# A change to a kernel

A Trainium2 kernel in Tile. Each change is traced through the code before it is run; then its result is given, and at the end why.

## The inputs

From the reference program:

~~~python
D_MODEL = 2048
BATCH = 1
SEQ = 512
DEPTH = 1
DEC_BATCH = 8
DEC_SEQ = 8
PAST_LEN = 2048
PAGE_SIZE = 128
ATT_HEADS = 8
ATT_HEAD_DIM = 128
ATT_WIDTH = ATT_HEADS * ATT_HEAD_DIM
DILATED_PATTERNS = ((128, 1), (512, 4), (2048, 16))
ATT_WINDOW_MAX = 2048
ATT_BLOCK = 128
ATT_SCALE = ATT_HEAD_DIM ** -0.5
N_REL_BUCKETS = 32
REL_MAX_DIST = 2048
SSM_WIDTH = 512
SSM_GROUP = 16
SSM_GROUPS = SSM_WIDTH // SSM_GROUP
SSM_STATE = 64
SGU_WIDTH = 512
SGU_HEADS = 4
SGU_HEAD_DIM = SGU_WIDTH // SGU_HEADS
SGU_CHUNK = 128
MIX_WIDTH = ATT_WIDTH + SSM_WIDTH + SGU_WIDTH
IN_COLS = 3 * ATT_WIDTH + SSM_WIDTH + 2 * SGU_WIDTH
FFN_HIDDEN = -((-8 * D_MODEL) // (3 * 256)) * 256
EPS = 1e-6
NEG_INF = -1e30
kernel_name = 'hybrid_dilated_s5_gmlp_decoder_step'
_first_inputs = setup_inputs
_narrow_inputs = setup_inputs
~~~

The reference program's inputs, by name, type and shape:

~~~text
x_prompt: float32 [1, 512, 2048]
x_sample: float32 [8, 8, 2048]
cache_attn_k: float32 [1, 8, 2048, 8, 128]
cache_attn_v: float32 [1, 8, 2048, 8, 128]
state_ssm_re: float32 [1, 8, 32, 64]
state_ssm_im: float32 [1, 8, 32, 64]
rel_bias: float32 [32, 8]
w_in: float32 [1, 2048, 4608]
w_out: float32 [1, 2048, 2048]
g_pre_mix: float32 [1, 2048]
g_post_mix: float32 [1, 2048]
g_mix_out: float32 [1, 2048]
ssm_lam_re: float32 [1, 32, 64]
ssm_lam_im: float32 [1, 32, 64]
ssm_log_step: float32 [1, 32]
ssm_b_re: float32 [1, 32, 64, 16]
ssm_b_im: float32 [1, 32, 64, 16]
ssm_c_re: float32 [1, 32, 16, 64]
ssm_c_im: float32 [1, 32, 16, 64]
ssm_d: float32 [1, 512]
ssm_w_glu: float32 [1, 512, 512]
ssm_b_glu: float32 [1, 512]
sgu_g: float32 [1, 512]
sgu_w: float32 [1, 4, 128, 128]
sgu_b: float32 [1, 4, 128]
g_pre_ffn: float32 [1, 2048]
g_post_ffn: float32 [1, 2048]
w_gate: float32 [1, 2048, 5632]
w_up: float32 [1, 2048, 5632]
w_down: float32 [1, 5632, 2048]
~~~

## The kernel

This version passes the check below. Parts that the changes do not touch are left out, as marked.

~~~python
import math
from contextlib import ExitStack
import numpy as np
import concourse.bass as bass
import concourse.tile as tile
from concourse import mybir
F32 = mybir.dt.float32
F32R = mybir.dt.float32r
I32 = mybir.dt.int32
AF = mybir.ActivationFunctionType
ALU = mybir.AluOpType
AX = mybir.AxisListType
PSUM = bass.MemoryType.PSUM
DRAM = bass.MemoryType.DRAM
P = 128
T = 576
HT = 288
NP_ = 512
EPS = 1e-6
ATT_SCALE = 128 ** -0.5
NEG = -1e30
FLOW = 3.0e38
NHID = 44
# ... lines 24 to 33 stand in the diff
    @property
    def t(self):
        return self.clk["PE"]
    def span(self, ap):
        name, dims = ap.tensor.name, list(ap.ap)
        lo = ap.offset
        if bass.MemoryType.DRAM not in str(ap.space):
            lo = lo % dims[0][0] if len(dims) > 1 and dims[0][0] > 0 else lo
            dims = dims[1:]
        return name, lo, lo + sum((n - 1) * abs(st) for st, n in dims) + 1
    def ready(self, ap, eng=None):
        name, lo, hi = self.span(ap)
        r = 0.0
        for a, b, e, w in self.writes.get(name, ()):
# ... lines 48 to 61 stand in the diff
            l.append((lo, hi, end, eng))
            self.writes[name] = l[-48:]
        if self.hold:
            self.end = max(self.end, end)
        return end
    def add(self, gen):
        s = [gen, self.t, False]
        self.streams.append(s)
        return s
    def _advance(self, s):
        self.end = 0.0
# ... lines 73 to 78 left out
        s[1] = self.end + 250.0
    def _pass(self):
        moved = False
        for s in list(self.streams):
            if s[2] or s[1] > self.t:
                continue
            if self.clk["DVE"] > self.t + 3000 or self.clk["ACT"] > self.t + 3000:
                continue
            c = sum(self.clk.values())
            self._advance(s)
            moved = moved or s[2] or sum(self.clk.values()) != c
# ... lines 90 to 94 left out
    def until(self, cond):
        n = 0
        while not cond():
            if not self._pass():
                n += 1
                assert n < 200000
                self.clk["PE"] += 100.0
    def drain(self, s=None):
        self.until((lambda: not self.streams) if s is None else (lambda: s[2]))
class Eng:
    def __init__(self, drv, eng, kind):
        self.drv, self.eng, self.kind = drv, eng, kind
    def __getattr__(self, fn):
        f = getattr(self.eng, fn)
        drv, kind = self.drv, self.kind
        def call(*args, **kw):
            r = f(*args, **kw)
            aps = [a for a in list(args) + list(kw.values()) if isinstance(a, bass.AP)]
            outs = [kw[k] for k in ("out", "accum_out") if isinstance(kw.get(k), bass.AP)]
            if "out" not in kw:
                outs.append(args[0])
            ins = [a for a in aps if not any(a is o for o in outs)]
            o = outs[0] if "out" in kw else args[0]
            n = max(1, math.prod(o.shape[1:]))
            if fn == "dma_start":
                b = o.shape[0] * n * 4.0
                run = list(o.ap)[-1][1] * 4.0 if list(o.ap)[-1][0] == 1 else 4.0
                drv.op("DMA", max(450.0, b / 360.0 * max(1.0, 512.0 / run)), outs, ins, 1600.0)
            elif kind == "PE":
                if fn == "transpose":
                    d = 30 + 0.62 * o.shape[0]
                elif kw["rhs"].dtype == F32R:
                    d = max(105, 0.4275 * n)
                elif o.shape[0] == 32:
# ... lines 129 to 131 left out
                drv.op("PE", d, outs, ins)
            elif kind == "DVE":
                if fn in ("tensor_copy", "tensor_scalar", "memset") and not any(bass.MemoryType.PSUM in str(a.space) for a in aps):
                    d = 68 + 0.53 * n
                elif fn == "scalar_tensor_tensor":
                    d = 62 + 1.16 * n
                elif fn == "tensor_tensor_reduce":
                    d = 130 + 1.07 * n
                elif fn == "tensor_reduce":
                    d = 70 + 1.07 * max(math.prod(a.shape[1:]) for a in ins)
                else:
                    d = 62 + 1.06 * n
                drv.op("DVE", d, outs, ins)
            elif kind == "ACT":
                drv.op("ACT", 170 + 0.84 * n + (90 if "accum_out" in kw else 0), outs, ins)
            else:
                drv.op("POOL", 100 + n, outs, ins)
            return r
        return call
class Slots:
    def __init__(self, tiles):
        self.free = list(tiles)
    def take(self):
        while not self.free:
            yield
        return self.free.pop(0)
    def take2(self):
        while len(self.free) < 2:
            yield
        return self.free.pop(0), self.free.pop(0)
    def give(self, *tiles):
        self.free.extend(tiles)
def build(tc, io, debug=None):
    nc = tc.nc
    es = ExitStack()
    es.enter_context(tc.manual_schedule())
    D = Driver()
    V, S, G, E, Q = (Eng(D, e, k) for e, k in ((nc.vector, "DVE"), (nc.scalar, "ACT"), (nc.gpsimd, "POOL"),
# ... lines 170 to 176 stand in the diff
    ap_ = es.enter_context(tc.tile_pool(name="ap", bufs=1, space=PSUM))
    stok = Slots([sp.tile([P, 512], F32, name="s%d" % i, tag="s%d" % i) for i in range(3)])
    accs = Slots([ap_.tile([P, 512], F32, name="acc")])
    def mm_tile():
        return mmp.tile([P, 2, 512], F32, name="mm", tag="mm")
    ident = cst.tile([P, P], F32, name="ident")
    ones = cst.tile([P, 1], F32, name="ones")
    gains = cst.tile([P, 5, 16], F32, name="gains")
    RS = cst.tile([P, T], F32, name="RS")
    sqacc = cst.tile([P, T], F32, name="sqacc")
    bglu = cst.tile([P, 4], F32, name="bglu")
    G_PRE, G_MIX, G_POST, G_FPRE, G_FPOST = range(5)
    mixd = dr.tile([16, P, T], F32, name="mixd")
    mbd = dr.tile([4, P, T], F32, name="mbd")
# ... lines 191 to 197 stand in the diff
    pieces = []
    for i in range(8):
        if i == 0:
            pieces.append(("A", io["wa"][0][:, :512]))
            pieces.append(("A", io["wa"][0][:, 512:]))
        else:
            pieces.append(("A", io["wa"][i]))
    for i in range(8):
        pieces.append(("B", io["wb"][i]))
    def tile_pieces(name, ap, *idx):
        pieces.append((name + (0,), ap[idx + (0,)]))
        pieces.append((name + (1,), ap[idx + (1,)]))
# ... lines 210 to 215 left out
    for m in range(16):
        pieces.append((("o1", m), io["wo"][m, 0]))
    for m in range(16):
        pieces.append((("o2", m), io["wo"][m, 1]))
    hid0 = 0
    for c, n in enumerate(CHUNKS):
        for i in range(n):
            hdn = hid0 + i
            if hdn == 0:
                for half in range(2):
                    for gu in range(2):
                        pieces.append((("gu", 0, gu, half), io["wgu"][0, gu, half]))
            else:
                for gu in range(2):
                    tile_pieces(("gu", hdn, gu), io["wgu"], hdn, gu)
        k0 = (n + 1) // 2
        for m in range(16):
            pieces.append((("dn", c, m, 0), io["wd%d" % c][m][:, :k0 * P]))
# ... lines 234 to 240 stand in the diff
        n = a.shape[1]
        r = wp.tile([P, n], F32, name="wr", tag="wr", bufs=2)
        Q.dma_start(r, a)
        PI["raw"].append((r, n))
    def split_next():
        r, n = PI["raw"][len(PI["split"])]
        hi = wp.tile([P, n], F32R, name="wh", tag="wh")
        lo = wp.tile([P, n], F32R, name="wl", tag="wl")
        S.activation(hi, r, AF.Copy)
        V.tensor_tensor(lo, r, hi.bitcast(F32), op=ALU.subtract)
        PI["split"].append((hi, lo))
    def pump(i):
        n = len(pieces)
        while len(PI["split"]) < min(i + SPLIT_AHEAD + 1, n):
# ... lines 255 to 257 left out
            while len(PI["raw"]) < min(len(PI["split"]) + 2, n):
# ... lines 259 to 266 left out
    def mm3(out, wh, wl, xh, xl, first, last):
        for n, (w, x) in enumerate(((wh, xh), (wh, xl), (wl, xh))):
            for b in range(2):
                E.matmul(out[b], lhsT=w, rhs=x[:, b * HT:(b + 1) * HT], start=first and n == 0,
                         stop=last and n == 2)
# ... lines 272 to 277 left out
    small = es.enter_context(tc.tile_pool(name="small", bufs=2))
    def rsqrt_small(v, n, bufs=2):
        y = small.tile([P, n], I32, name="rq_y", tag="rq_y%d" % n, bufs=bufs)
        hv = small.tile([P, n], F32, name="rq_h", tag="rq_h%d" % n, bufs=bufs)
        t = small.tile([P, n], F32, name="rq_t", tag="rq_t%d" % n, bufs=bufs)
        V.tensor_scalar(y, v.bitcast(I32), 1, None, op0=ALU.logical_shift_right)
# ... lines 284 to 293 left out
    def rs_chain(sq, dim, out, rs_keep=None):
        p, q = yield from stok.take2()
        for i in range(5):
            E.matmul(p[:, i:i + 1], lhsT=sq[:, tok(i)], rhs=ones, start=True, stop=True)
        yield
        v = small.tile([P, 5], F32, name="rv", tag="rv")
        V.tensor_scalar(v, p[:, :5], 1.0 / dim, EPS, op0=ALU.mult, op1=ALU.add)
        r = rsqrt_small(v, 5)
        if rs_keep is not None:
            V.tensor_copy(rs_keep, r)
        yield
        for i in range(4):
            E.matmul(q[:, i * P:(i + 1) * P], lhsT=r[:, i:i + 1].to_broadcast([P, P]), rhs=ident,
                     start=True, stop=True)
        E.matmul(p[:, 64:128], lhsT=r[:, 4:5].to_broadcast([P, P]), rhs=ident[:, 64:128],
                 start=True, stop=True)
        yield
        S.activation(out[:, :NP_], q, AF.Copy)
        S.activation(out[:, NP_:], p[:, 64:128], AF.Copy)
        stok.give(p, q)
        yield
    RSt = cst.tile([P, 5], F32, name="RSt")
    zsp = tc.tile_pool(name="zsp", bufs=1)
    zs_ = zsp.__enter__()
    early = tc.tile_pool(name="early", bufs=1, side="right")
    ep = early.__enter__()
    stp = tc.tile_pool(name="stp", bufs=2, side="right")
# ... lines 321 to 325 left out
    def split_x(k):
        g = gains[:, G_PRE, k:k + 1]
        S.activation(XH[:, k], xr[k], AF.Copy, scale=g)
        V.scalar_tensor_tensor(XL[:, k], xr[k], g, XH[:, k].bitcast(F32), op0=ALU.mult, op1=ALU.subtract)
        if k == 0:
            S.activation(sqacc, xr[k], AF.Square)
        else:
            q = st.tile([P, T], F32, name="xq", tag="xq", bufs=2)
            S.activation(q, xr[k], AF.Square)
# ... lines 335 to 343 left out
    G.memset(ones, 1.0)
# ... lines 345 to 351 left out
    class Later:
        def __init__(self, eng, ops):
            self.eng, self.ops = eng, ops
        def __getattr__(self, fn):
            return lambda *a, **k: self.ops.append(lambda: getattr(self.eng, fn)(*a, **k))
# ... lines 357 to 503 left out
    def setup_B(q):
        pr = prm[q]
# ... lines 506 to 514 left out
        V.tensor_tensor(ta, br, e1, op=ALU.mult)
        yield
        V.tensor_tensor(ba, bi, e2, op=ALU.mult)
        next_prm(q + 2)
        yield
        V.tensor_tensor(ba, ba, ta, op=ALU.add)
# ... lines 521 to 535 left out
    def setup_C(q):
        while len(y_done) < q - 1:
            yield
        pr = prm[4 + q]
# ... lines 540 to 552 left out
        V.tensor_tensor(ca, ca, ta, op=ALU.add)
# ... lines 554 to 596 left out
        while q not in BT or D.ready(BT[q][0]) > D.t:
# ... lines 598 to 661 left out
        while q not in h_done or q not in DT or D.ready(DT[q][0]) > D.t:
# ... lines 663 to 690 left out
    def glu():
# ... lines 692 to 702 left out
        for m in range(4):
# ... lines 704 to 716 left out
            sv = sg.rearrange("p (j k) -> p j k", j=8)
# ... lines 718 to 741 left out
        V.tensor_tensor(WS, WS, t1, op=ALU.add)
        swap(t2, h0)
        V.tensor_tensor(t2, t2, g["G8I"][:, :, 0:1].to_broadcast(sh), op=ALU.mult)
        V.tensor_tensor(WS, WS, t2, op=ALU.add)
# ... lines 746 to 750 left out
    stok.free = []
# ... lines 752 to 797 left out
    def chain_all():
        ub = D.add(u_bounce())
        yield from rs_chain(sqacc, 2048, RS, RSt)
        t = yield from utok.take()
        tv = t.rearrange("p (k j) -> p k j", j=8)
        V.tensor_tensor(tv[:, 8:72], RS[:, :NP_].rearrange("p (k j) -> p k j", j=8),
                        mk8[:, None, :].to_broadcast([P, 64, 8]), op=ALU.mult)
        V.tensor_tensor(tv[:, 0:8], RS[:, NP_:].rearrange("p (k j) -> p k j", j=8),
                        mk8[:, None, :].to_broadcast([P, 8, 8]), op=ALU.mult)
        V.tensor_reduce(RSu, tv, axis=AX.X, op=ALU.add)
        utok.give(t)
        while not ub[2]:
            yield
        for q in range(4):
            yield from stage_W(q)
            if q % 2:
                while "G8I" not in g:
# ... lines 815 to 822 left out
    sgp = tc.tile_pool(name="sgp", bufs=1, side="right")
    gp = sgp.__enter__()
    gB = gp.tile([P, 512], F32, name="gB")
    Q.dma_start(gB, io["sgu_g"].to_broadcast([P, 512]))
    wT = gp.tile([P, 4, P], F32, name="wT")
    Q.dma_start(wT, io["sgu_wT"])
    tru = utok.free.pop(0)
# ... lines 830 to 835 left out
    Q.dma_start(bsg, io["sgu_b"].to_broadcast([P, 4, P]))
    pa, pb = mm_tile(), mm_tile()
    pvs = [pa[:, 0], pa[:, 1], pb[:, 0], pb[:, 1], ax]
    for k in range(16):
# ... lines 840 to 843 left out
        if k == 4:
            V.tensor_tensor(wT, wT, tri[:, None, :].to_broadcast([P, 4, P]), op=ALU.mult)
            V.tensor_tensor(w8, w8, tri8[:, None, :].to_broadcast([P, 4, 64]), op=ALU.mult)
            utok.give(tru)
        for i in range(5):
            for n, (x, w) in enumerate(((XH, hi), (XL, hi), (XH, lo))):
                E.matmul(pvs[i], lhsT=x[:, k, tok(i)], rhs=w[:, k % 2], start=(k == 0 and n == 0),
                         stop=(k == 15 and n == 2))
            D.work()
    if debug: print("CLK B end", {k: int(v) for k, v in D.clk.items()})
    gv = []
    ln = [small.tile([P, 5], F32, name="ln%d" % i, tag="ln%d" % i) for i in range(3)]
    for i in range(5):
        gv.append(gp.tile([P, 512], F32, name="gv%d" % i))
    for i in range(2):
        V.tensor_scalar(gv[i], pvs[i], RSt[:, i:i + 1], None, op0=ALU.mult)
    for i in (2, 3, 4, 0, 1):
        src, sc = (gv[i], 1.0) if i < 2 else (pvs[i], RSt[:, i:i + 1])
        S.activation(gv[i], src, AF.Gelu_apprx_tanh, scale=sc, accum_out=ln[0][:, i:i + 1])
    accs.give(ax)
    def sgu_v():
        V.tensor_scalar(ln[0], ln[0], -1.0 / 512, None, op0=ALU.mult)
        yield
        sq = yield from utok.take()
        for i in range(5):
            S.activation(sq[:, :512], gv[i], AF.Square, bias=ln[0][:, i:i + 1], accum_out=ln[1][:, i:i + 1])
# ... lines 870 to 874 left out
        for i in (4, 0, 1, 2, 3):
            V.tensor_scalar(gv[i], gv[i], ln[0][:, i:i + 1], r[:, i:i + 1], op0=ALU.add, op1=ALU.mult)
            V.tensor_tensor(gv[i], gv[i], gB, op=ALU.mult)
            mix_s.append(D.add(sgu_mix(i)))
            yield
    def sgu_mix(i):
        yield
        while D.ready(gv[i]) > D.t:
# ... lines 883 to 885 left out
        p = yield from stok.take()
        m0 = yield from utok.take()
        mb = m0[:, :512].rearrange("p (h t) -> p h t", h=4)
        for h in range(4):
            if i < 4:
                E.matmul(p[:, h * P:(h + 1) * P], lhsT=gv[i][:, h * P:(h + 1) * P], rhs=wT[:, h], start=True, stop=True)
            else:
                E.matmul(p[:, h * 64:(h + 1) * 64], lhsT=gv[i][:, h * P:(h + 1) * P], rhs=w8[:, h], start=True, stop=True)
# ... lines 894 to 896 left out
        else:
            mv = mb.rearrange("p h t -> p (h t)")[:, :256]
            V.tensor_tensor(mv.rearrange("p (h n t) -> p h n t", h=4, n=8),
                            p[:, :256].rearrange("p (h n t) -> p h n t", h=4, n=8),
                            bsg[:, :, None, 0:8].to_broadcast([P, 4, 8, 8]), op=ALU.add)
        stok.give(p)
        yield
        if i < 4:
            Q.dma_start(mbd[:, :, i * P:(i + 1) * P].rearrange("h p t -> p h t"), mb)
        else:
            Q.dma_start(mbd[:, :, NP_:].rearrange("h p t -> p h t"), mv.rearrange("p (h t) -> p h t", h=4))
        utok.give(m0)
# ... lines 909 to 930 stand in the diff
        h2 = halves(ps)
        k = 0
        tot = sum(n for _, n in names)
        for nm, n in names:
            hi, lo = piece(nm)
            for kk in range(n):
                mm3(h2, hi[:, kk], lo[:, kk], XH[:, xk0 + k], XL[:, xk0 + k], k == 0, k == tot - 1)
                k += 1
# ... lines 939 to 941 left out
    def sgu_out(h, ps):
        gu = gp.tile([P, T], F32, name="gu", tag="gu", bufs=2)
        V.tensor_tensor(v2(gu), pv(ps), v2(RS), op=ALU.mult)
# ... lines 945 to 947 left out
        V.tensor_tensor(gu, gu, mb, op=ALU.mult)
        G.dma_start(mixd[4 + h], gu)
        add_sq(sgu_sq, gu, h == 0, gp.tile([P, T], F32, name="gq", tag="gq"))
    def dma_when(out, src):
        while D.ready(src) > D.t:
            yield
        Q.dma_start(out, src)
# ... lines 955 to 963 left out
    heads = [(h, w) for h in range(8) for w in range(3)]
    for h, w in heads[:3]:
# ... lines 966 to 970 left out
    gup = tc.tile_pool(name="gup", bufs=1, side="right")
# ... lines 972 to 979 left out
    while not ssm_s[2] and nh < 24:
        head_tile(*heads[nh])
        nh += 1
    if debug: print("heads before attention", nh, {k: int(v) for k, v in D.clk.items()})
    D.drain()
    if debug == "early":
        Q.dma_start(io["o_y"][0:4].rearrange("a p t -> p a t"), yd.rearrange("(a p) j k -> p a (j k)", a=4))
        Q.dma_start(io["dbg"][0:8], mixd[0:8])
        early.__exit__(None, None, None)
        zsp.__exit__(None, None, None)
        es.close()
        return
    early.__exit__(None, None, None)
    ppm = tc.tile_pool(name="ppm", bufs=1)
    pp = ppm.__enter__()
    spm = tc.tile_pool(name="spm", bufs=1, side="right")
    sq_ = spm.__enter__()
    att_sq = sq_.tile([P, T], F32, name="att_sq")
    QP = [sq_.tile([P, 2, 2, 4, 32], F32, name="QP%d" % i) for i in range(2)]
    KN = [sq_.tile([P, 2, 64], F32, name="KN%d" % i) for i in range(2)]
# ... lines 1000 to 1160 stand in the diff
                yield
            V.tensor_reduce(mx[:, 4:5], mx[:, 0:4], axis=AX.X, op=ALU.max)
            V.tensor_scalar(mx[:, 5:6], mx[:, 4:5], -1.0, None, op0=ALU.mult)
            yield
            S.activation(sw, sw, AF.Exp, bias=mx[:, 5:6], accum_out=mx[:, 6:7])
            yield
            V.reciprocal(mx[:, 7:8], mx[:, 6:7])
            V.tensor_scalar(mx[:, 8:12], sel, mx[:, 7:8], None, op0=ALU.mult)
            pt = sq_.tile([P, 11, P], F32, name="Ps", tag="Ps")
            for b in range(3):
                p = yield from stok.take()
                for i in range(4 * b, min(4 * b + 4, 11)):
                    w = P if i < 10 else 64
                    E.transpose(p[:w, (i % 4) * P:(i % 4 + 1) * P], sw[:, i * P:i * P + w], ident)
                yield
                if b < 2:
                    S.activation(pt[:, 4 * b:4 * b + 4], p.rearrange("p (i r) -> p i r", i=4), AF.Copy)
                else:
                    S.activation(pt[:, 8:10], p[:, :256].rearrange("p (i r) -> p i r", i=2), AF.Copy)
                    S.activation(pt[:64, 10], p[:64, 256:384], AF.Copy)
                stok.give(p)
# ... lines 1182 to 1248 stand in the diff
        for w in range(3):
            src = (qd, io["o_k"], io["o_v"])[w][2 * pr:2 * pr + 2, :, NP_:]
            while D.ready(src) > D.t:
                yield
            Q.dma_start(t[:, w], src.rearrange("h p t -> p h t"))
        yield
        i = pr % 2
        for hh in range(2):
            for n4 in range(2):
                S.activation(QP[i][:, hh, n4, :, n4 * 16 + hh * 8:n4 * 16 + hh * 8 + 8],
# ... lines 1259 to 1265 stand in the diff
        yield
        S.activation(VN[i], p[:64, :256].rearrange("p (h e) -> p h e", h=2), AF.Copy)
# ... lines 1268 to 1278 stand in the diff
        spm.__exit__(None, None, None)
        ppm.__exit__(None, None, None)
        zsp.__exit__(None, None, None)
        es.close()
        return
    ppm.__exit__(None, None, None)
    zsp.__exit__(None, None, None)
    zp = tc.tile_pool(name="zp", bufs=1)
    zpool = zp.__enter__()
    Z2 = zpool.tile([P, 16, T], F32, name="Z2")
    mp = tc.tile_pool(name="mp", bufs=1)
    mpool = mp.__enter__()
    def mix_tile(k, rs):
        m = mpool.tile([P, T], F32, name="mx", tag="mx", bufs=3)
        Q.dma_start(m, mixd[k])
        if rs is not None:
            V.tensor_tensor(m, m, rs, op=ALU.mult)
        g = gains[:, G_MIX, k:k + 1]
        S.activation(XH[:, k], m, AF.Copy, scale=g)
# ... lines 1298 to 1301 left out
    for m in range(16):
        ps = main_tile([(("o1", m), 8)])
        S.activation(v2(Z2[:, m]), pv(ps), AF.Copy)
    D.drain()
    RSa = att_sq
    r_s = D.add(rs_chain(att_sq, 1024, RSa))
# ... lines 1308 to 1319 left out
    trp = tc.tile_pool(name="trp", bufs=1, side="right")
# ... lines 1321 to 1323 left out
    for k in range(16):
# ... lines 1325 to 1329 left out
        G.dma_start(x2d[k], x2)
        g = gains[:, G_FPRE, k:k + 1]
        S.activation(XH[:, k], x2, AF.Copy, scale=g)
# ... lines 1333 to 1343 left out
    ffm = tc.tile_pool(name="ffm", bufs=1, side="right")
# ... lines 1345 to 1349 left out
    for c, n in enumerate(CHUNKS):
        for i in range(n):
# ... lines 1352 to 1364 left out
            S.activation(AH[:, i], u1, AF.Copy)
# ... lines 1366 to 1394 left out
    es.close()
def _bucket(dist):
    dist = np.asarray(dist)
    df = np.maximum(dist, 1).astype(np.float32)
    large = 16 + (np.log(df / np.float32(16)) / np.float32(math.log(2048 / 16)) * np.float32(16)).astype(np.int32)
    return np.where(dist < 16, dist, np.minimum(large, 31))
def _count(d):
    return ((d >= 0) & (d <= 128)).astype(int) + ((d >= 0) & (d % 4 == 0) & (d <= 512)) + \
        ((d >= 0) & (d % 16 == 0) & (d <= 2048))
def _consts():
    f = np.float32
    c = {"ident": np.eye(P, dtype=f)}
    s = np.arange(P)
    c["tri"] = (s[:, None] <= s[None, :]).astype(f)
    r, q = np.arange(P) - 64, np.arange(64)
    c["tri8"] = ((r[:, None] >= 0) & (r[:, None] // 8 == q[None] // 8) & (r[:, None] % 8 <= q[None] % 8)).astype(f)
# ... lines 1411 to 1434 stand in the diff
def _lay(inp):
    f = np.float32
    a = {k: np.asarray(v) for k, v in inp.items()}
    o = dict(_consts())
    x = np.concatenate([a["x_prompt"].reshape(512, 2048), a["x_sample"].reshape(64, 2048)], 0)
    o["xT"] = x.T.reshape(16, P, T).transpose(1, 0, 2)
    w = a["w_in"][0]
    o["wa"] = w[:, 3072:3584].reshape(8, 2, P, 512).transpose(0, 2, 1, 3).reshape(8, P, 1024)
    o["wb"] = w[:, 4096:4608].reshape(8, 2, P, 512).transpose(0, 2, 1, 3).reshape(8, P, 1024)
    def tiles(w, nh=2):
        k, m = w.shape
        return w.reshape(nh, k // P // nh, P, m // P, P).transpose(3, 0, 2, 1, 4).reshape(m // P, nh, P, k // nh)
    o["wi"] = tiles(np.concatenate([w[:, :3072], w[:, 3584:4096]], 1))
    wo = a["w_out"][0]
    o["wo"] = tiles(np.concatenate([wo[1024:], wo[:1024]], 0))
    o["wgu"] = np.stack([tiles(a["w_gate"][0]), tiles(a["w_up"][0])], 1)
    wd = a["w_down"][0].reshape(NHID, P, 16, P)
    h0 = 0
    for c, n in enumerate(CHUNKS):
        o["wd%d" % c] = wd[h0:h0 + n].transpose(2, 1, 0, 3).reshape(16, P, n * P)
        h0 += n
    gm = a["g_mix_out"][0]
    o["gains"] = np.stack([v.reshape(16, P).T for v in (a["g_pre_mix"][0], np.concatenate([gm[1024:], gm[:1024]]),
                                                        a["g_post_mix"][0], a["g_pre_ffn"][0], a["g_post_ffn"][0])], 1)
    o["bglu"] = a["ssm_b_glu"][0].reshape(4, P).T
    o["wglu"] = a["ssm_w_glu"][0].reshape(4, P, 512).transpose(1, 0, 2)
    def dup(v):
        return np.concatenate([v, v], 0)
# ... lines 1463 to 1466 left out
    o["ssmb"] = np.stack([dup(b).reshape(P, 4, 8, 16) for b in bs], 0).reshape(2, 2, P, 4, 8, 16) \
        .transpose(0, 3, 2, 1, 4, 5)
    o["dsk"] = a["ssm_d"][0].reshape(32, 16).T
    o["h0"] = np.concatenate([a[k][0].transpose(2, 1, 0) for k in ("state_ssm_re", "state_ssm_im")], 0)
    o["sgu_g"] = a["sgu_g"]
    sw = a["sgu_w"][0]
    o["sgu_wT"] = sw.transpose(2, 0, 1)
    w8 = np.zeros((P, 4, 64), f)
    for n in range(8):
        w8[64 + n * 8:72 + n * 8, :, n * 8:n * 8 + 8] = sw[:, :8, :8].transpose(2, 0, 1)
    o["sgu_w8"] = w8
    o["sgu_b"] = a["sgu_b"]
    rel = a["rel_bias"]
# ... lines 1480 to 1492 stand in the diff
    k0 = 0
    for c, n in enumerate(KW):
        o["kt%d" % c] = ck[..., k0:k0 + n].reshape(4, 2, 2, P, 4 * n)
        k0 += n
    cv = a["cache_attn_v"][0][:, keep].reshape(2, 4, 10, P, 4, 2, P)
    o["vc"] = cv.transpose(4, 2, 3, 1, 0, 5, 6).reshape(4, 10, P, 2048)
    return {k: np.ascontiguousarray(v) for k, v in o.items()}
_OUTS = {"o_y": (16, P, T), "o_k": (8, P, T), "o_v": (8, P, T), "o_ssm_p": (P, 32), "o_ssm_s": (P, 32, 8),
         "o_sgu_v": (64, 512)}
def kernel(**inputs):
# ... lines 1503 to 1506 left out
    arrays, io = {}, {}
    for name, a in _lay(inputs).items():
        arrays[f"in_{name}_dram"] = a
        io[name] = nc.dram_tensor(f"in_{name}_dram", a.shape, mybir.dt.from_np(a.dtype), kind="ExternalInput").ap()
    for name, shape in _OUTS.items():
        io[name] = nc.dram_tensor(f"{name}_dram", shape, F32, kind="ExternalOutput").ap()
# ... lines 1513 to 1516 left out
    c = np.ascontiguousarray
    y = g["o_y"].reshape(2048, T).T
    k, v = (g[n].transpose(2, 0, 1) for n in ("o_k", "o_v"))
    sp, ss = g["o_ssm_p"], g["o_ssm_s"]
    return (c(y[:512]).reshape(1, 512, 2048), c(y[512:]).reshape(8, 8, 2048),
            c(k[:512]).reshape(1, 1, 512, 8, P), c(v[:512]).reshape(1, 1, 512, 8, P),
            c(sp[:64].T).reshape(1, 1, 32, 64), c(sp[64:].T).reshape(1, 1, 32, 64),
            c(k[512:]).reshape(1, 8, 8, 8, P), c(v[512:]).reshape(1, 8, 8, 8, P),
            c(ss[:64].transpose(2, 1, 0)).reshape(1, 8, 32, 64), c(ss[64:].transpose(2, 1, 0)).reshape(1, 8, 32, 64),
            c(g["o_sgu_v"]).reshape(1, 8, 8, 512))
~~~

## The check

Each version is built for the chip and then run in the instruction-level simulator with its race detector on. The run must end, and the outputs must be finite and agree with the reference within bounds. A version can fail by a data race, a semaphore race, a deadlock, NaN or inf, wrong values, a read of memory that it has not written, or a refusal by the build. The simulator fills memory that was never written with NaN and refuses most reads of bytes that still belong to an earlier tile. Tile gives a tile its slot at its first write; tiles of one tag take their slots in the order in which the code first writes them, while other ready work may be reordered; a deadlock over slots is found when the kernel is built.

## Change 1, to the kernel above

~~~diff
--- before.py
+++ after.py
@@ -24,10 +24,13 @@
 CHUNKS = [9, 9, 9, 9, 8]
 MAGIC = 12582912.0
 KW = [512, 256, 512]
+TBW = 648
+NKV = 6
 class Driver:
     def __init__(self):
         self.clk = {"PE": 0.0, "DVE": 0.0, "ACT": 0.0, "POOL": 0.0, "DMA": 0.0}
         self.writes = {}
+        self.reads = {}
         self.streams = []
         self.end = 0.0
         self.hold = True
@@ -48,14 +51,23 @@
             if a < hi and lo < b:
                 r = max(r, e + (130.0 if w == eng else 220.0))
         return r
+    def free(self, ap):
+        return self.reads.get(ap.tensor.name, 0.0)
     def op(self, eng, dur, outs, ins, fixed=0.0):
         start = self.clk[eng]
         for a in ins:
             start = max(start, self.ready(a, eng))
+        if eng == "DMA":
+            for a in outs:
+                if bass.MemoryType.DRAM not in str(a.space):
+                    start = max(start, self.free(a))
         end = start + dur
         self.clk[eng] = end
         if eng == "DMA":
             end += fixed
+        for a in ins:
+            n = a.tensor.name
+            self.reads[n] = max(self.reads.get(n, 0.0), end + 100.0)
         for o in outs:
             name, lo, hi = self.span(o)
             l = [x for x in self.writes.get(name, ()) if not (lo <= x[0] and x[1] <= hi)]
@@ -170,7 +182,7 @@
                                                (nc.tensor, "PE"), (nc.sync, "SP")))
     cst = es.enter_context(tc.tile_pool(name="cst", bufs=1))
     xp = es.enter_context(tc.tile_pool(name="xp", bufs=1))
-    wp = es.enter_context(tc.tile_pool(name="wp", bufs=3))
+    wp = es.enter_context(tc.tile_pool(name="wp", bufs=2))
     dr = es.enter_context(tc.tile_pool(name="dr", bufs=1, space=DRAM))
     mmp = es.enter_context(tc.tile_pool(name="mmp", bufs=2, space=PSUM))
     sp = es.enter_context(tc.tile_pool(name="sp", bufs=1, space=PSUM))
@@ -191,7 +203,7 @@
     x2d = dr.tile([16, P, T], F32, name="x2d")
     ud = dr.tile([512, 8, 72], F32, name="ud")
     yd = dr.tile([512, 8, 72], F32, name="yd")
-    tbd = dr.tile([8, P, 640], F32, name="tbd")
+    tbd = dr.tile([8, P, TBW], F32, name="tbd")
     qd = dr.tile([8, P, T], F32, name="qd")
     XH = xp.tile([P, 16, T], F32R, name="XH")
     XL = xp.tile([P, 16, T], F32R, name="XL")
@@ -234,7 +246,7 @@
             pieces.append((("dn", c, m, 1), io["wd%d" % c][m][:, k0 * P:]))
         hid0 += n
     PI = {"raw": [], "split": []}
-    SPLIT_AHEAD = 2
+    SPLIT_AHEAD = 1
     cur = [0]
     def raw_load():
         a = pieces[len(PI["raw"])][1]
@@ -909,22 +921,22 @@
     mix_s = []
     sgu_s = D.add(sgu_v())
     def bias_tables(pool):
-        ohp = pool.tile([32, 640], F32, name="ohp")
+        ohp = pool.tile([32, TBW], F32, name="ohp")
         rel = pool.tile([32, 8], F32, name="rel")
-        lnp = pool.tile([8, 640], F32, name="lnp")
+        lnp = pool.tile([8, TBW], F32, name="lnp")
         Q.dma_start(ohp, io["ohp"])
         Q.dma_start(rel, io["rel"])
-        Q.dma_start(lnp, io["lncp"].to_broadcast([8, 640]))
+        Q.dma_start(lnp, io["lncp"].to_broadcast([8, TBW]))
         yield
         p, q = yield from stok.take2()
         E.matmul(p[:8], lhsT=rel, rhs=ohp[:, :512], start=True, stop=True)
-        E.matmul(q[:8, :P], lhsT=rel, rhs=ohp[:, 512:], start=True, stop=True)
+        E.matmul(q[:8, :TBW - 512], lhsT=rel, rhs=ohp[:, 512:], start=True, stop=True)
         yield
         V.tensor_tensor(lnp[:, :512], p[:8], lnp[:, :512], op=ALU.add)
-        V.tensor_tensor(lnp[:, 512:], q[:8, :P], lnp[:, 512:], op=ALU.add)
+        V.tensor_tensor(lnp[:, 512:], q[:8, :TBW - 512], lnp[:, 512:], op=ALU.add)
         stok.give(p, q)
         yield
-        Q.dma_start(tbd, lnp[:, None, :].to_broadcast([8, P, 640]))
+        Q.dma_start(tbd, lnp[:, None, :].to_broadcast([8, P, TBW]))
         yield
     def main_tile(names, xk0=0):
         ps = mm_tile()
@@ -1000,161 +1012,144 @@
     VN = [sq_.tile([64, 2, P], F32, name="VN%d" % i) for i in range(2)]
     for q in QP:
         G.memset(q, 0.0)
-    ohb = sq_.tile([P, 2, 520], F32, name="ohb")
-    Q.dma_start(ohb, io["ohb"])
     oha = sq_.tile([32, 96], F32, name="oha")
     Q.dma_start(oha, io["oha"])
-    masks = sq_.tile([P, 584], F32, name="masks")
+    masks = sq_.tile([P, 72], F32, name="masks")
     Q.dma_start(masks, io["masks"])
     sel = sq_.tile([P, 4], F32, name="sel")
     Q.dma_start(sel, io["sel"])
+    rrow = sq_.tile([32, 4, P], F32, name="rrow")
+    Q.dma_start(rrow, io["relrow"])
     psw = Slots([pp.tile([P, 1280], F32, name="Sp")])
     ptw = Slots([pp.tile([P, 1280], F32, name="Pt")])
     OFQ = [0, 128, 384, 768]
     OFK = [0, 512, 896, 1152]
     vn_ready = {}
     ztok = Slots([tuple(pp.tile([P, T], F32, name="z%s%d" % (c, i)) for c in "qkv") for i in range(2)])
-    def prompt_stream(h, z):
+    def wait_all(ss):
+        while not all(x[2] for x in ss):
+            yield
+    def prompt_scores(h, z, vt, st4, sw):
         zq, zk, zv = z
-        pr, hh = divmod(h, 2)
         tb = pp.tile([P, 512], F32, name="tb", tag="tb", bufs=2)
-        Q.dma_start(tb, bass.AP(tensor=tbd.tensor, offset=tbd.offset + h * P * 640 + 127, ap=[[639, P], [1, 512]]))
-        vt = pp.tile([P, 4, P], F32, name="vt", tag="vt", bufs=1)
-        p = yield from stok.take()
-        for c in range(4):
-            E.transpose(p[:, c * P:(c + 1) * P], zv[:, c * P:(c + 1) * P], ident)
-        yield
-        S.activation(vt, p.rearrange("p (c e) -> p c e", c=4), AF.Copy)
-        stok.give(p)
-        yield
-        sw = yield from psw.take()
-        st4 = small.tile([P, 4, 4], F32, name="st4", tag="st4")
-        for qb in range(4):
-            n = P * (qb + 1)
-            sv = sw[:, OFQ[qb]:OFQ[qb] + n]
+        Q.dma_start(tb, bass.AP(tensor=tbd.tensor, offset=tbd.offset + h * P * TBW + 135, ap=[[TBW - 1, P], [1, 512]]))
+        def values():
             p = yield from stok.take()
-            E.matmul(p[:, :n], lhsT=zq[:, qb * P:(qb + 1) * P], rhs=zk[:, :n], start=True, stop=True)
-            yield
-            V.tensor_tensor_reduce(sv, p[:, :n], tb[:, 512 - n:512], 1.0, -FLOW, op0=ALU.add, op1=ALU.max,
-                                   accum_out=st4[:, 0, qb:qb + 1])
+            for c in range(4):
+                E.transpose(p[:, c * P:(c + 1) * P], zv[:, c * P:(c + 1) * P], ident)
+            yield
+            S.activation(vt, p.rearrange("p (c e) -> p c e", c=4), AF.Copy)
             stok.give(p)
-            V.tensor_scalar(st4[:, 1, qb:qb + 1], st4[:, 0, qb:qb + 1], -1.0, None, op0=ALU.mult)
-            yield
-            S.activation(sv, sv, AF.Exp, bias=st4[:, 1, qb:qb + 1], accum_out=st4[:, 2, qb:qb + 1])
-            yield
-            V.reciprocal(st4[:, 3, qb:qb + 1], st4[:, 2, qb:qb + 1])
-            V.tensor_scalar(sv, sv, st4[:, 3, qb:qb + 1], None, op0=ALU.mult)
-            yield
+        def rows(qbs):
+            yield
+            for qb in qbs:
+                n = P * (qb + 1)
+                sv = sw[:, OFQ[qb]:OFQ[qb] + n]
+                p = yield from stok.take()
+                E.matmul(p[:, :n], lhsT=zq[:, qb * P:(qb + 1) * P], rhs=zk[:, :n], start=True, stop=True)
+                yield
+                V.tensor_tensor_reduce(sv, p[:, :n], tb[:, 512 - n:512], 1.0, -FLOW, op0=ALU.add, op1=ALU.max,
+                                       accum_out=st4[:, 0, qb:qb + 1])
+                stok.give(p)
+                V.tensor_scalar(st4[:, 1, qb:qb + 1], st4[:, 0, qb:qb + 1], -1.0, None, op0=ALU.mult)
+                yield
+                S.activation(sv, sv, AF.Exp, bias=st4[:, 1, qb:qb + 1], accum_out=st4[:, 2, qb:qb + 1])
+                yield
+                V.reciprocal(st4[:, 3, qb:qb + 1], st4[:, 2, qb:qb + 1])
+                V.tensor_scalar(sv, sv, st4[:, 3, qb:qb + 1], None, op0=ALU.mult)
+                yield
+        yield from wait_all([D.add(rows((3, 0))), D.add(rows((2, 1))), D.add(values())])
+        ztok.give(z)
+    def prompt_out(h, vt, sw):
         pt = yield from ptw.take()
-        for kb in range(4):
-            p = yield from stok.take()
-            for qb in range(kb, 4):
-                E.transpose(p[:, (qb - kb) * P:(qb - kb + 1) * P],
-                            sw[:, OFQ[qb] + kb * P:OFQ[qb] + (kb + 1) * P], ident)
-            n = P * (4 - kb)
-            yield
-            S.activation(pt[:, OFK[kb]:OFK[kb] + n], p[:, :n], AF.Copy)
-            stok.give(p)
-            yield
+        def turn(kbs):
+            for kb in kbs:
+                p = yield from stok.take()
+                for qb in range(kb, 4):
+                    E.transpose(p[:, (qb - kb) * P:(qb - kb + 1) * P],
+                                sw[:, OFQ[qb] + kb * P:OFQ[qb] + (kb + 1) * P], ident)
+                n = P * (4 - kb)
+                yield
+                S.activation(pt[:, OFK[kb]:OFK[kb] + n], p[:, :n], AF.Copy)
+                stok.give(p)
+                yield
+        yield from wait_all([D.add(turn((0, 3))), D.add(turn((1, 2)))])
         psw.give(sw)
         p = yield from stok.take()
         for kb in (3, 2, 1, 0):
             n = P * (4 - kb)
             E.matmul(p[:, kb * P:], lhsT=vt[:, kb], rhs=pt[:, OFK[kb]:OFK[kb] + n], start=(kb == 3),
                      stop=(kb == 0), skip_group_check=True)
-            yield
+        yield
         ptw.give(pt)
         ot = pp.tile([P, NP_], F32, name="ot", tag="ot", bufs=2)
         S.activation(ot, p, AF.Copy)
-        q = pp.tile([P, NP_], F32, name="oq", tag="oq", bufs=1)
+        stok.give(p)
+        yield
+        Q.dma_start(mixd[8 + h][:, :NP_], ot)
         if h == 0:
-            S.activation(att_sq[:, :NP_], p, AF.Square)
+            S.activation(att_sq[:, :NP_], ot, AF.Square)
         else:
-            S.activation(q, p, AF.Square)
+            q = pp.tile([P, NP_], F32, name="oq", tag="ot", bufs=2)
+            S.activation(q, ot, AF.Square)
             V.tensor_tensor(att_sq[:, :NP_], att_sq[:, :NP_], q, op=ALU.add)
-        stok.give(p)
-        G.dma_start(mixd[8 + h][:, :NP_], ot)
-        ztok.give(z)
-        yield
-    KV = {"i": 0, "t": []}
+        yield
+    kvs = Slots([sq_.tile([P, 1024], F32, name="kv%d" % i) for i in range(NKV)])
     kv_src = []
     for pr in range(4):
         for c in range(3):
             for hh in range(2):
                 for n4 in range(2):
-                    kv_src.append((io["kt%d" % c][pr, hh, n4], 4 * KW[c]))
+                    a = io["kt%d" % c][pr, hh, n4]
+                    kv_src += [a[:, i:i + 1024] for i in range(0, 4 * KW[c], 1024)]
         for t in range(10):
-            kv_src.append((io["vc"][pr, t], 2048))
+            kv_src += [io["vc"][pr, t][:, i:i + 1024] for i in (0, 1024)]
+    kv_in = []
     def kv_load():
-        i = len(KV["t"])
-        if i >= len(kv_src):
-            return
-        a, n = kv_src[i]
-        t = sq_.tile([P, 2048], F32, name="kv", tag="kv", bufs=2)
-        Q.dma_start(t[:, :n], a)
-        KV["t"].append(t[:, :n])
+        for a in kv_src:
+            t = yield from kvs.take()
+            while D.free(t) > D.t:
+                yield
+            Q.dma_start(t, a)
+            kv_in.append(t)
     def kv_get():
-        i = KV["i"]
-        KV["i"] += 1
-        while len(KV["t"]) < i + 2 and len(KV["t"]) < len(kv_src):
-            kv_load()
-        while D.ready(KV["t"][i]) > D.t:
-            yield
-        return KV["t"][i]
+        while not kv_in or D.ready(kv_in[0]) > D.t:
+            yield
+        return kv_in.pop(0)
     qk_ready = {}
-    pair_done = []
     def sample_all():
         D.add(pair_in(0))
         for pr in range(4):
-            rsel = sq_.tile([P, 2, P], F32, name="rsel", tag="rsel")
-            Q.dma_start(rsel, io["relsel"][pr])
-            rrow = sq_.tile([32, P], F32, name="rrow", tag="rrow")
-            Q.dma_start(rrow, io["relrow"][pr])
             while not qk_ready.get(pr):
                 yield
+            qp, kn, vn = QP[pr % 2], KN[pr % 2], VN[pr % 2]
+            bm, bc = qk_ready[pr]
             if pr < 3:
                 D.add(pair_in(pr + 1))
-            qp, kn, vn = QP[pr % 2], KN[pr % 2], VN[pr % 2]
             sw = sq_.tile([P, 1344], F32, name="Ss", tag="Ss")
             mx = small.tile([P, 12], F32, name="smx", tag="smx")
             off = 0
             for c in range(4):
                 n = (KW + [64])[c]
                 p = yield from stok.take()
-                if c < 2:
-                    E.matmul(p[:, :n], lhsT=rrow, rhs=oha[:, 64 * c:64 * c + n // 8, None].to_broadcast([32, n // 8, 8]),
-                             start=True, stop=False)
-                    yield
-                elif c == 2:
-                    for kt in range(2):
-                        E.matmul(p, lhsT=rsel[:, kt], rhs=ohb[:, kt, :512], start=(kt == 0), stop=False)
-                        yield
-                else:
-                    for kt in range(2):
-                        E.matmul(p[:, :64], lhsT=rsel[:, kt], rhs=ohb[:, kt, None, 512:520].to_broadcast([P, 8, 8]),
-                                 start=(kt == 0), stop=False)
-                    yield
                 for hh in range(2):
                     for n4 in range(2):
-                        last = hh == 1 and n4 == 1
+                        first, last = hh == 0 and n4 == 0, hh == 1 and n4 == 1
                         if c < 3:
-                            kt_ = yield from kv_get()
-                            kt_ = kt_.rearrange("p (j k) -> p j k", j=4)
-                            for j in range(4):
-                                E.matmul(p[32 * j:32 * j + 32, :n], lhsT=qp[:, hh, n4, j], rhs=kt_[:, j],
-                                         start=False, stop=last)
-                            yield
+                            per = 1024 // n
+                            for j0 in range(0, 4, per):
+                                kt_ = yield from kv_get()
+                                for j in range(j0, j0 + per):
+                                    E.matmul(p[32 * j:32 * j + 32, :n], lhsT=qp[:, hh, n4, j],
+                                             rhs=kt_[:, (j - j0) * n:(j - j0 + 1) * n], start=first, stop=last)
+                                kvs.give(kt_)
+                                yield
                         else:
                             E.matmul(p[:, :64], lhsT=qp[:, hh, n4].rearrange("p j r -> p (j r)"), rhs=kn[:, hh],
-                                     start=False, stop=last)
-                            yield
+                                     start=first, stop=last)
+                yield
                 ov, pvv = sw[:, off:off + n], p[:, :n]
-                if c < 2:
-                    ov = ov.rearrange("p (a t) -> p a t", t=8)
-                    pvv = pvv.rearrange("p (a t) -> p a t", t=8)
-                    mk = masks[:, None, 0:8].to_broadcast([P, n // 8, 8])
-                else:
-                    mk = masks[:, 8:520] if c == 2 else masks[:, 520:584]
+                mk = bm[:, off:off + n] if c < 2 else (bc[:, :512] if c == 2 else bm[:, 768:])
                 V.tensor_tensor_reduce(ov, pvv, mk, 1.0, -FLOW, op0=ALU.add, op1=ALU.max, accum_out=mx[:, c:c + 1])
                 stok.give(p)
                 off += n
@@ -1182,67 +1177,88 @@
                 yield
             acc = yield from accs.take()
             for t in range(10):
-                v = yield from kv_get()
-                v = v.rearrange("p (j x) -> p j x", j=4)
-                for j in range(4):
-                    E.matmul(acc[32 * j:32 * j + 32], lhsT=pt[:, t, 32 * j:32 * j + 32], rhs=v[:, j],
-                             start=(t == 0), stop=False, skip_group_check=True)
-                yield
+                for j0 in (0, 2):
+                    v = yield from kv_get()
+                    for j in (j0, j0 + 1):
+                        E.matmul(acc[32 * j:32 * j + 32], lhsT=pt[:, t, 32 * j:32 * j + 32],
+                                 rhs=v[:, (j - j0) * 512:(j - j0 + 1) * 512],
+                                 start=(t == 0), stop=False, skip_group_check=True)
+                    kvs.give(v)
+                    yield
             while not vn_ready.get(pr):
                 yield
             E.matmul(acc, lhsT=pt[:64, 10], rhs=vn[:, None].to_broadcast([64, 2, 2, P]), start=False, stop=True,
                      skip_group_check=True)
             yield
-            od = sq_.tile([P, P], F32, name="od", tag="od")
-            V.tensor_scalar(od, acc[:, :P], mx[:, 8:9], None, op0=ALU.mult)
-            for r in range(1, 4):
-                V.scalar_tensor_tensor(od, acc[:, r * P:(r + 1) * P], mx[:, 8 + r:9 + r], od, op0=ALU.mult, op1=ALU.add)
-            accs.give(acc)
-            pair_done.append(pr)
-            yield
-            p = yield from stok.take()
-            E.transpose(p[:, :P], od, ident)
-            yield
-            osb = sq_.tile([P, 2, 64], F32, name="osb", tag="osb")
-            src = p[:, :P].rearrange("p (j a h t) -> p j a h t", j=4, a=2, h=2)
-            for hh in range(2):
-                S.activation(osb[:, hh].rearrange("p (a j t) -> p j a t", a=2, j=4), src[:, :, :, hh], AF.Copy)
-            stok.give(p)
-            yield
-            G.dma_start(mixd[8 + 2 * pr:10 + 2 * pr, :, NP_:].rearrange("h p t -> p h t"), osb)
-            if pr == 0:
-                S.activation(att_sq[:, NP_:], osb[:, 0], AF.Square)
-            for hh in range(1 if pr == 0 else 0, 2):
-                q = sq_.tile([P, 64], F32, name="osq", tag="osq")
-                S.activation(q, osb[:, hh], AF.Square)
-                V.tensor_tensor(att_sq[:, NP_:], att_sq[:, NP_:], q, op=ALU.add)
-            yield
-    def prompt_all():
-        nxt = yield from load_z(0)
-        for h in range(8):
-            z = nxt
-            ld = D.add(pre_z(h + 1)) if h < 7 else None
-            yield from prompt_stream(h, z)
-            if ld is not None:
-                while not ld[2]:
-                    yield
-                nxt = zpre.pop()
-    zpre = []
-    def pre_z(h):
-        z = yield from load_z(h)
-        zpre.append(z)
+            D.add(sample_out(pr, acc, mx))
+    def sample_out(pr, acc, mx):
+        od = sq_.tile([P, P], F32, name="od", tag="od")
+        V.tensor_scalar(od, acc[:, :P], mx[:, 8:9], None, op0=ALU.mult)
+        for r in range(1, 4):
+            V.scalar_tensor_tensor(od, acc[:, r * P:(r + 1) * P], mx[:, 8 + r:9 + r], od, op0=ALU.mult, op1=ALU.add)
+        accs.give(acc)
+        yield
+        p = yield from stok.take()
+        E.transpose(p[:, :P], od, ident)
+        yield
+        osb = sq_.tile([P, 2, 64], F32, name="osb", tag="osb")
+        src = p[:, :P].rearrange("p (j a h t) -> p j a h t", j=4, a=2, h=2)
+        for hh in range(2):
+            S.activation(osb[:, hh].rearrange("p (a j t) -> p j a t", a=2, j=4), src[:, :, :, hh], AF.Copy)
+        stok.give(p)
+        yield
+        Q.dma_start(mixd[8 + 2 * pr:10 + 2 * pr, :, NP_:].rearrange("h p t -> p h t"), osb)
+        if pr == 0:
+            S.activation(att_sq[:, NP_:], osb[:, 0], AF.Square)
+        for hh in range(1 if pr == 0 else 0, 2):
+            q = sq_.tile([P, 64], F32, name="osq", tag="osq")
+            S.activation(q, osb[:, hh], AF.Square)
+            V.tensor_tensor(att_sq[:, NP_:], att_sq[:, NP_:], q, op=ALU.add)
+        yield
     def load_z(h):
         z = yield from ztok.take()
         for w in range(3):
             while (h, w) not in z_at or not z_at[h, w][2]:
                 yield
             src = (qd, io["o_k"], io["o_v"])[w][h]
-            while D.ready(src) > D.t:
+            while max(D.ready(src), D.free(z[w])) > D.t:
                 yield
             Q.dma_start(z[w], src)
-        yield
-        return z
+        zpre.append(z)
+    zpre = []
+    def prompt_all():
+        ld = D.add(load_z(0))
+        outs = []
+        for h in range(8):
+            yield from wait_all([ld])
+            z = zpre.pop()
+            if h < 7:
+                ld = D.add(load_z(h + 1))
+            while D.ready(z[2]) > D.t:
+                yield
+            sw = yield from psw.take()
+            vt = pp.tile([P, 4, P], F32, name="vt", tag="vt", bufs=2)
+            st4 = small.tile([P, 4, 4], F32, name="st4", tag="st4")
+            yield from prompt_scores(h, z, vt, st4, sw)
+            outs.append(D.add(prompt_out(h, vt, sw)))
+        yield from wait_all(outs)
     def pair_in(pr):
+        bc = sq_.tile([P, 520], F32, name="bc", tag="bc")
+        for jn in range(8):
+            Q.dma_start(bc[16 * jn:16 * jn + 16],
+                        bass.AP(tensor=tbd.tensor, offset=tbd.offset + 2 * pr * P * TBW + 7,
+                                ap=[[P * TBW, 2], [TBW - 1, 8], [1, 520]]))
+        bm = sq_.tile([P, 832], F32, name="bm", tag="bm")
+        p = yield from stok.take()
+        E.matmul(p[:, :96], lhsT=rrow[:, pr], rhs=oha, start=True, stop=True)
+        yield
+        V.tensor_tensor(bm[:, :768].rearrange("p (a t) -> p a t", t=8), masks[:, None, :8].to_broadcast([P, 96, 8]),
+                        p[:, :96, None].to_broadcast([P, 96, 8]), op=ALU.add)
+        stok.give(p)
+        yield
+        V.tensor_tensor(bm[:, 768:].rearrange("p (n t) -> p n t", t=8), masks[:, 8:].rearrange("p (n t) -> p n t", t=8),
+                        bc[:, None, 512:].to_broadcast([P, 8, 8]), op=ALU.add)
+        yield
         while not all((2 * pr + hh, w) in z_at and z_at[2 * pr + hh, w][2] for hh in range(2) for w in range(3)):
             yield
         t = sq_.tile([P, 3, 2, 64], F32, name="zsm", tag="zsm")
@@ -1259,7 +1275,7 @@
                              t[:, 0, hh, 32 * n4:32 * n4 + 32].rearrange("p (j t) -> p j t", j=4), AF.Copy)
         S.activation(KN[i], t[:, 1], AF.Copy)
         yield
-        qk_ready[pr] = True
+        qk_ready[pr] = bm, bc
         p = yield from stok.take()
         for hh in range(2):
             E.transpose(p[:64, hh * P:(hh + 1) * P], t[:, 2, hh], ident)
@@ -1268,11 +1284,14 @@
         stok.give(p)
         vn_ready[pr] = True
         yield
+    kvl_s = D.add(kv_load())
+    sam_s = D.add(sample_all())
     prs = D.add(prompt_all())
-    sam_s = D.add(sample_all())
     for h, w in heads[nh:]:
         head_tile(h, w)
+    if debug: print("heads done", {k: int(v) for k, v in D.clk.items()})
     D.drain(prs)
+    if debug: print("prompts done", {k: int(v) for k, v in D.clk.items()})
     if debug == "phase1":
         D.drain()
         Q.dma_start(io["dbg"], mixd)
@@ -1411,24 +1430,14 @@
     def lnc(d):
         n = _count(d)
         return np.where(n > 0, np.log(np.maximum(n, 1)), NEG).astype(f)
-    y = 511 - np.arange(640)
+    y = 519 - np.arange(TBW)
     c["ohp"] = ((_bucket(np.maximum(y, 0))[None] == np.arange(32)[:, None]) & (y >= 0)[None]).astype(f)
     c["lncp"] = lnc(y)[None]
     rows = np.arange(P)
     tr, nr = rows % 8, (rows // 16 % 2) * 4 + rows // 32
-    i = np.arange(512)
-    ohb = np.zeros((2, 4, 32, 520), f)
-    for t in range(8):
-        d = np.concatenate([512 + t - i, t - np.arange(8)])
-        ohb[t // 4, t % 4, _bucket(np.maximum(d, 0)), np.arange(520)] = (d >= 0)
-    c["ohb"] = np.ascontiguousarray(ohb.reshape(2, P, 520).transpose(1, 0, 2))
     c["oha"] = (_bucket(2048 - 16 * np.arange(48 * 2))[None] == np.arange(32)[:, None]).astype(f)
-    mask = np.full((P, 8 + 512 + 64), NEG, f)
-    mask[:, :8] = np.where(tr[:, None] == np.arange(8)[None], 0, NEG)
-    mask[:, 8:520] = lnc(512 + tr[:, None] - i[None])
-    kn = np.arange(64)
-    mask[:, 520:] = np.where(nr[:, None] == kn[None] // 8, lnc(tr[:, None] - kn[None] % 8), NEG)
-    c["masks"] = mask
+    c["masks"] = np.concatenate([np.where(tr[:, None] == np.arange(8)[None], 0, NEG),
+                                 np.where(nr[:, None] == np.arange(64)[None] // 8, 0, NEG)], 1).astype(f)
     c["mk8"] = (rows[:, None] % 8 == np.arange(8)[None]).astype(f)
     c["sel"] = (rows[:, None] // 8 % 4 == np.arange(4)[None]).astype(f)
     return c
@@ -1480,13 +1489,10 @@
     o["rel"] = rel
     rows = np.arange(P)
     hr, tr = rows // 8 % 2, rows % 8
-    rsel = np.zeros((4, 2, 4, 32, P), f)
-    rrow = np.zeros((4, 32, P), f)
+    rrow = np.zeros((32, 4, P), f)
     for pr in range(4):
         for r in range(P):
-            rsel[pr, tr[r] // 4, tr[r] % 4, :, r] = rel[:, 2 * pr + hr[r]]
-            rrow[pr, :, r] = rel[:, 2 * pr + hr[r]]
-    o["relsel"] = rsel.reshape(4, 2, P, P).transpose(0, 2, 1, 3)
+            rrow[:, pr, r] = rel[:, 2 * pr + hr[r]]
     o["relrow"] = rrow
     keep = np.concatenate([np.arange(1536).reshape(96, 16)[:, :8].ravel(), np.arange(1536, 2048)])
     ck = a["cache_attn_k"][0][:, keep].reshape(2, 4, 1280, 4, 2, P).transpose(3, 4, 0, 5, 1, 2)
~~~

### Trace

1. The hunks in order.
   - Constants `TBW = 648`, `NKV = 6`; `Driver` gains `reads` and `free` (Python-side clock model).
   - Pool `wp` goes from 3 to 2 buffers and `SPLIT_AHEAD` from 2 to 1 (tags `wh`, `wl`).
   - DRAM tile `tbd` becomes [8,128,648]; `bias_tables` is widened to match.
   - `ohb` and `rsel` go; `masks` shrinks to [128,72]; `rrow` becomes one [32,4,128] tile.
   - The prompt attention is split into `prompt_scores` and `prompt_out` with sub-streams; `vt` has 2 buffers, and `oq` joins tag `ot`.
   - `kv` becomes six manual [128,1024] tiles in `kvs`, filled by the `kv_load` stream.
   - `sample_all` drops the bias matmuls; `sample_out` is separate; `load_z` is a stream.
   - `pair_in` gains `bc` (eight DMAs from `tbd`) and `bm` (a PE matmul and two VectorE adds), handed over through `qk_ready[pr] = bm, bc`.
   - The host constants follow.

2. The table indices. `y = 519 - x`. The prompt offset 135 with row step 647 reads x = 135 - p + c, so y = 384 + p - c; the old table gave 511 - 127 + p - c, the same. The highest column is 135 + 511 = 646 < 648. For `bc`, offset 7 gives x = 7 - t + i, y = 512 + t - i for i < 512 and t - (i - 512) for the last eight. The lowest x is 0 (t=7, i=0) and the highest is 526. Destination row 16·jn + 8·h + t agrees with `rows // 8 % 2` and `rows % 8`. The values are right. The second matmul of `bias_tables` has width 136, which fits a bank.

3. The mask ranges. `KW` is 512, 256, 512, then 64. `bm[:, 0:512]`, `bm[:, 512:768]`, `bc[:, :512]` and `bm[:, 768:]` (64 of 832) agree with `off`. 96·8 = 768 agrees with `oha`'s 96 columns. VectorE takes one PSUM tensor input here, `p[:, :96, None]`, which is within the Trainium skill's limit of one PSUM tensor input per VectorE instruction.

4. The start flags. Is each quadrant started once? With n = 512, `per` = 2: the first (hh, n4) sends j = 0,1 and then j = 2,3 with `start=first`. Each writes its own 32 partitions, so each quadrant gets one start. With n = 256, `per` = 4. The Trainium skill's PSUM page makes the zero region bank × quadrant, so no start clears another's sum. This closes.

5. The weight tiles. `pump(i)` splits up to `i + SPLIT_AHEAD + 1`, now pieces i and i+1 in 2 slots. Before, it was i to i+2 in 3 slots. The slot of i+1 is that of i-1, whose matmuls `main_tile` emits before it asks for piece i. The printed part closes; lines 255–257 and 259–266 are left out.

6. Prompt tags. `vt(h+2)` needs `sw` from `psw.take()`, which `prompt_out(h+1)` gives only after it got `pt`, given by `prompt_out(h)` behind its last use of `vt(h)`. Two buffers suffice. `ot` and `oq` alternate in two slots; the next `ot` follows emission of the readers.

7. Space. Per partition in the attention phase, `kv` adds 8192, `rrow` 1536, `bc` 2080, `bm` 3328 and `vt` 2048 bytes. Removed are `ohb` 4160, `masks` 2048, `rsel` 1024, `oq` 2048 and, at 4096 bytes each for the 1024-column pieces, one `wh` and one `wl`. The sum is 17184 - 17472 = -288 bytes. No growth there.

8. The slots of `bc` and `bm`. Both come from `sq_`, opened with `tc.tile_pool(name="spm", bufs=1, side="right")`. The tags are fixed, `tag="bc"` and `tag="bm"`, with no `bufs=` argument, so each has one slot. The question: is the tile of pair pr+1 first written after the last read of pair pr is emitted?

9. The emission for pr = 0. `pair_in(0)` writes `bc0` and `bm0`, then sets `qk_ready[0]`. `sample_all` passes its wait, takes `bm, bc = qk_ready[pr]` and at once runs `D.add(pair_in(pr + 1))`. It goes on to c = 0, whose scores need 4·2 = 8 `kv_get` tiles, each followed by a `yield`. The new stream has start time `self.t`, so it becomes eligible in a following pass. Its code before the first possible `yield` is the eight `Q.dma_start(bc[16 * jn:...])`: they write `bc1`.
   The reads of `bc0` come at c = 2, after 8 + 4 + 8 = 20 kv tiles and as many yields, each pushing the stream forward by 250 ns of model time. The last read of `bm0`, `bm[:, 768:]`, is later still, at c = 3. So `bc1`'s first write is emitted well before `bc0`'s read.

10. What the write of `bc1` waits on. One slot means `bc0` must be released, and a release depends on all of its accessors, including the c = 2 `tensor_tensor_reduce` on VectorE emitted later. That instruction needs 20 kv tiles. `kvs` holds six, so at most six can be loaded before the scores consume any; the rest are `Q.dma_start(t, a)` by `kv_load` on the same SP queue, behind the `bc1` DMAs. Under the code's `tc.manual_schedule()` with emission order kept, SP waits for VectorE, VectorE for PE, and PE for kv loads queued behind SP's wait. That is a cycle.

11. Does reordering of ready work break it? If the kv loads could pass the `bc1` DMA, `bc0` could be released. `bm` remains. `pair_in(1)` takes a `stok` tile p, writes it by matmul, and reads it in the VectorE add whose output is `bm1`. That add waits for `bm0`'s release, so for the c = 3 read. `stok.give(p)` follows in emission, and there are three `stok` tiles, rotated by `free.pop(0)` among the c = 1, 2, 3 scores and the prompt rows.
    A score matmul that takes p must wait for the blocked add, and c = 3 comes after it. The prompt stream's use of p also joins the chain, since it holds the same tile in order. On an in-order VectorE queue the add blocks the score reductions directly, as they are emitted behind it; the Trainium skill calls that queue strict FIFO. So a second cycle exists beside the first.

12. Do other pairs or the old code show the intended pattern? `QP`, `KN` and `VN` have two explicit copies selected by `pr % 2`, precisely because `pair_in(pr + 1)` runs beside the scores of pr. `zsm` is finished inside `pair_in`. The removed `rsel` was written at the top of the loop after the previous pair's scores. Only `bc` and `bm` live across `pair_in` and the scores with one slot.

13. Remaining places. The `bc` DMA pairs [16,520] with [2,8,520], equal counts of 8320; whether the builder accepts the differing dims is not shown. `rrow`, `oha` and `masks` are loaded before use. `smx` has two buffers for `sample_out`, and `Ss` is rewritten only after the pair's transposes are emitted.

14. Weighing. The arithmetic, flags and space close. The one-slot tags `bc` and `bm` are rewritten for pair 1 before pair 0's reads are emitted, on every schedule of the driver that the printed lines allow, and the release then waits on work behind the waiter. The forecast is a slot deadlock found at the build. The shape of the `bc` DMA is the lesser alternative.

Verdict before the run: it deadlocks (chance of passing: 14 in 100).

### Result

The version deadlocked.

~~~text
DeadlockException: Deadlock detected!
Tile bc_3487 (needed by I-3488, InstDMACopy from kernel.py::123) is waiting for a slot of tag 'bc' (without tag= or offset=, a tile's tag is its name) of pool 'spm' (bufs=1); all of that tag's slots are held by bc_3235.
Tile bm_3496 (needed by I-3548, InstTensorTensor from kernel.py::123) is waiting for a slot of tag 'bm' (without tag= or offset=, a tile's tag is its name) of pool 'spm' (bufs=1); all of that tag's slots are held by bm_3244.
If the tiles on a line above must be live at the same time, raise bufs= for their tag or give some of them another tag.
  line 1519, in kernel: with _tile.TileContext(nc) as tc:
~~~

## Trying a fix

Steps 8 to 10 found this fault. The message confirms both tags of pool `spm` (bufs=1): `bc_3487`, needed by I-3488, waits on `bc_3235`; `bm_3496`, needed by I-3548, waits on `bm_3244`. The early `D.add(pair_in(pr + 1))` must follow the four score reductions.

~~~diff
--- before.py
+++ after.py
@@ -1125,6 +1125,4 @@
             qp, kn, vn = QP[pr % 2], KN[pr % 2], VN[pr % 2]
             bm, bc = qk_ready[pr]
-            if pr < 3:
-                D.add(pair_in(pr + 1))
             sw = sq_.tile([P, 1344], F32, name="Ss", tag="Ss")
             mx = small.tile([P, 12], F32, name="smx", tag="smx")
@@ -1155,4 +1153,6 @@
                 off += n
                 yield
+            if pr < 3:
+                D.add(pair_in(pr + 1))
             V.tensor_reduce(mx[:, 4:5], mx[:, 0:4], axis=AX.X, op=ALU.max)
             V.tensor_scalar(mx[:, 5:6], mx[:, 4:5], -1.0, None, op0=ALU.mult)
~~~

The last reads of `bc` and `bm` stand in the c loop, so every reader is emitted before `pair_in(pr + 1)` writes either tag. Each release then waits only on earlier work. No bytes are added, whereas `bufs=2` on both tags would add 5408 bytes per partition against an unprinted total. The message shows the `bc` DMA already traced, which lessens that doubt. What remains is a hidden fault in the reshaped streams, weights or values. Chance of passing: 77 in 100.

The patched version passed the check.

The run confirms that starting `pair_in(pr + 1)` after the score loop cures the fault for the check, with one slot per tag; the version was not run on a chip. The first try's "must follow the four score reductions" is too strong: `bufs=2` on both tags is another place to mend, if its 5408 bytes per partition fit. The patch gives up the overlap of the next pair's preparation with the current pair's scores.

## Why change 1 failed

The rule is that a slot is freed only after every access of its tile, so a write into a tag's only slot may not be emitted ahead of the old tile's reads when those reads depend on work behind that write. It comes from the message and the slot order of the tags. Before the change the early `D.add` was harmless: there was no `bc` or `bm`, and `QP`, `KN` and `VN` had two copies.

On a chip. The build stops while the instructions are being ordered, so no program exists and nothing reaches a chip.

The trace in hindsight. Steps 8 to 10 decided it and hold; step 11 adds the same wait for `bm`. Step 13's doubt about the `bc` DMA shapes is settled: the build reached ordering, and those lines stand unchanged in the patched version, which passed. Step 11's link through the `stok` tiles and the prompt stream is not confirmed by the message, and the message does not name the queue that closes step 10's cycle either. Step 5 rested partly on left-out lines.

To carry over. When a stream that prepares the next item's tiles is started before the current item's reads are emitted, check every tag it writes whose tile outlives it. With one slot, and a last read of the old tile that depends on work behind the new write, that write must be emitted after the read, by a later start or by a wait inside the stream, or the tag needs a second slot.
